# A change to a kernel

A Trainium2 kernel in raw Bass. Each change is traced through the code before it is run; then its result is given, and at the end why.

## The inputs

From the reference program:

~~~python
D_MODEL = 2048
BATCH = 1
SEQ = 256
DEPTH = 1
CHUNK = 64
D_MIX = D_MODEL
D_CONV = D_MIX // 2
D_MLSTM = D_MIX - D_CONV
CONV_K = 3
M_HEADS = 8
M_HEAD_DIM = D_MLSTM // M_HEADS
D_IN = 3 * D_CONV + 4 * D_MLSTM + 2 * M_HEADS
PEER_HEADS = 8
N_KEYS = 128
N_EXPERTS = N_KEYS * N_KEYS
PEER_TOPK = 16
PEER_QDIM = 256
PEER_HALF = PEER_QDIM // 2
PEER_BLOCK = 128
ALPHA = (2 * DEPTH) ** 0.25
BETA = (8 * DEPTH) ** -0.25
LN_EPS = 1e-5
Q_BLOCK = 128
D_MIX_2 = D_MODEL
HGRN_WIDTH = D_MIX_2 // 2
HGRN_DK = 128
HGRN_HEADS = HGRN_WIDTH // HGRN_DK
HGRN_DV = HGRN_WIDTH // HGRN_HEADS
FOX_WIDTH = D_MIX_2 - HGRN_WIDTH
FOX_HEAD_DIM = 128
FOX_HEADS = FOX_WIDTH // FOX_HEAD_DIM
D_FF = ((8 * D_MODEL // 3 + 255) // 256) * 256
CONV_WIDTH = 3
EPS = 1e-6
FOX_GATE_BIAS_OFFSET = 2.0
IN_SIZES = (HGRN_HEADS * HGRN_DK, HGRN_HEADS * HGRN_DK, HGRN_WIDTH, HGRN_WIDTH,
            FOX_WIDTH, FOX_WIDTH, FOX_WIDTH, FOX_HEADS)
D_IN_2 = sum(IN_SIZES)
def setup_inputs(seed=0):
    out = dict(first_inputs(seed))
    for name, value in second_inputs(seed + 1).items():
        if name != "x":
            out[name + "_2"] = value
    return out
def setup_inputs(seed=0):
    import zlib
    import numpy as np
    out = dict(_drawn_inputs(seed))
    spreads = {}
    factors = {'ln_in_b': 2.806,
     'conv_b': 8.0,
     'mh_norm_g': 4.107,
     'ln1_b': 3.117,
     'ln2_b': 3.267,
     'norm1_gain_2': 2.834,
     'hgrn_norm_gain_2': 7.79,
     'fox_gate_bias_2': 3.011,
     'norm2_gain_2': 11.127,
     'ffn_conv_b_2': 31.701,
     'final_norm_gain_2': 21.442}
    for name, (base, spread) in spreads.items():
        noise = np.random.default_rng([zlib.crc32(name.encode()), seed]).standard_normal(out[name].shape)
        drawn = base * np.exp(spread * noise) if base else spread * noise
        out[name] = __import__('jax').numpy.asarray(drawn.astype(out[name].dtype))
    for name, factor in factors.items():
        out[name] = (out[name] * factor).astype(out[name].dtype)
    return out
~~~

## The kernel

This version passes the check below. Parts that the changes do not touch are left out, as marked.

~~~python
from contextlib import ExitStack
import concourse.bass as bass
from concourse import mybir
F32 = mybir.dt.float32
F32R = mybir.dt.float32r
I32 = mybir.dt.int32
U32 = mybir.dt.uint32
ALU = mybir.AluOpType
ACT = mybir.ActivationFunctionType
AX = mybir.AxisListType.X
ds = bass.ds
P = 128
T = 256
TB = T // P
D = 2048
DC = D // P
W = 512
UC = 4
UNITS = DC // UC
H = 8
# ... lines 21 to 26 left out
FPAIRS = FF // W
NEXP = 16384
NKEY = 128
TOPK = 16
ALPHA = 2.0 ** 0.25
LN_EPS = 1e-5
RMS_EPS = 1e-6
LOWEST = -3.0e38
# ... lines 35 to 40 stand in the diff
def wait_alone(eng, sem, value, passed):
    eng.wait_ge(sem, value).then_inc(passed, 1)
class Chain:
    def __init__(self, eng, sem, passed):
        self.eng, self.sem, self.passed, self.n, self.reg, self.per = eng, sem, passed, 0, None, 0
    def __call__(self, instruction, *signals):
        self.n += 1
        instruction.then_inc(self.sem, 1)
        value = self.n if self.reg is None else self.reg * self.per + self.n
        for s in signals:
            self.eng.wait_ge(self.sem, value).then_inc(s, 1)
        if not signals and self.reg is None:
            self.eng.wait_ge(self.sem, value)
        elif not signals:
            wait_alone(self.eng, self.sem, value, self.passed)
    def enter(self, reg, first, per):
        self.reg, self.per, self.at = reg, per, self.n
        self.n -= first * per
    def leave(self, first, trips):
        made = self.n + first * self.per - self.at
        assert made == self.per, f"the loop's body makes {made} links"
        self.n = self.at + trips * self.per
        self.reg = None
# ... lines 64 to 67 left out
def build(nc, inp, out, ctx):
    def sem(name):
        return ctx.enter_context(nc.semaphore(name))
    class S:
        x_in = sem("x_in")
        norm_in = sem("norm_in")
# ... lines 74 to 82 left out
        pool_passed = sem("pool_passed")
# ... lines 84 to 89 left out
        tm_ready = sem("tm_ready")
        xt_ps = sem("xt_ps")
        xt_hi = sem("xt_hi")
        xt_lo = sem("xt_lo")
# ... lines 94 to 124 left out
        scores_cp = sem("scores_cp")
# ... lines 126 to 128 left out
        dot_done = sem("dot_done")
        dots_ready = sem("dots_ready")
        gelu_ready = sem("gelu_ready")
        ew_ready = sem("ew_ready")
        diag_ready = sem("diag_ready")
# ... lines 134 to 141 stand in the diff
        f_ready = sem("f_ready")
        lnf_ready = sem("lnf_ready")
        b_ready = sem("b_ready")
# ... lines 145 to 175 left out
        final = sem("final")
# ... lines 177 to 180 left out
    def at(name, kb, shape, dt=F32):
        return nc.alloc_sbuf_tensor_at(name, [P, *shape], dt, offset=base + int(kb * K))
# ... lines 183 to 185 left out
    XH = at("XH", 64, [DC, T], F32R)
    XL = at("XL", 80, [DC, T], F32R)
    RES = at("RES", 96, [TB, D])
    MIX = at("MIX", 112, [DC, T])
    GAIN = at("GAIN", 112, [D])
    BIAS = at("BIAS", 120, [D])
    ident = at("ident", 128, [P])
# ... lines 193 to 201 left out
    SM = 137.25
# ... lines 203 to 205 left out
    mv = at("mv", SM + 0.75, [TB, 2])
    rstd = at("rstd", SM + 0.8125, [TB])
    msq = at("msq", SM + 0.84375, [TB])
# ... lines 209 to 218 left out
    PH = 139
# ... lines 220 to 238 left out
    HS = PH + 66.5
# ... lines 240 to 244 left out
    hr = at("hr", HS + 0.625, [H])
    nmax = at("nmax", HS + 0.75, [2, TB])
    psum_ = at("psum_", HS + 0.8125, [2, TB])
    stats = at("stats", HS + 0.875, [TB, 4, 6])
# ... lines 249 to 268 left out
    KE = at("KE", PH + 54.5, [NCH - 1, DH])
    E2 = at("E2", PH + 24, [2, 384])
    PM2 = at("PM2", PH + 27, [2, 384])
# ... lines 272 to 278 stand in the diff
    best = at("best", TK + 2, [2, TOPK])
    bidx = at("bidx", TK + 2.125, [2, TOPK], U32)
# ... lines 281 to 293 left out
    vidx = at("vidx", TK + 3.375, [2, TOPK], U32)
    dots = at("dots", TK + 3.5, [2, TOPK])
    acts = at("acts", TK + 3.625, [2, TOPK])
    ew = at("ew", TK + 3.75, [2, TOPK])
# ... lines 298 to 307 stand in the diff
    al = [at(f"al{k}", PH + 50 + k, [T], F32R) for k in range(2)]
    PS = ctx.enter_context(nc.psum_tensor("PS", [P, 8, 512], F32))
    raw_full = [sem(f"raw_full{k}") for k in range(UNITS)]
    hi_full = [sem(f"hi_full{k}") for k in range(2)]
    lo_full = [sem(f"lo_full{k}") for k in range(2)]
    w_free = [sem(f"w_free{k}") for k in range(2)]
    evac = [sem(f"evac{k}") for k in range(2)]
    u_full = [sem(f"u_full{k}") for k in range(RING)]
    v_full = [sem(f"v_full{k}") for k in range(RING)]
    def w_view(w):
        return w[0].rearrange("(c p) n -> p c n", p=P)
    def load_unit(sp, s, u, src):
        if not (isinstance(s, int) and s == 0):
            sp.wait_ge(lo_full[u % 2], (s - 1) * 2 + u // 2 + 1)
        sp.dma_start(raw[u][:], src).then_inc(raw_full[u], 16)
    def split_hi(act, s, u):
        act.wait_ge(raw_full[u], (s + 1) * 16)
        if not (isinstance(s, int) and s == 0 and u < 2):
            act.wait_ge(w_free[u % 2], s * 2 + u // 2)
        act.copy(wh[u % 2][:], raw[u][:]).then_inc(hi_full[u % 2], 1)
    def split_lo(dve, s, u):
        dve.wait_ge(hi_full[u % 2], s * 2 + u // 2 + 1)
        dve.tensor_tensor(wl[u % 2][:], raw[u][:], wh[u % 2][:].bitcast(F32),
                          ALU.subtract).then_inc(lo_full[u % 2], 1)
    def slab_ready(eng, s):
        eng.wait_ge(w_free[1], s * 2 + 2)
    def lead(eng, split, s0):
        split(eng, s0, 0)
        split(eng, s0, 1)
# ... lines 337 to 356 left out
    def pe_slab(pe, half, buf, cm, events=None, slab=None, x_in=None):
        if not (isinstance(half, int) and half == 0):
            pe.wait_ge(evac[buf], half)
        for u in range(UNITS):
# ... lines 361 to 363 left out
            mm_unit(pe, u, buf, cm).then_inc(w_free[u % 2], 1)
            for f in (events or {}).get((slab, u), ()):
                f()
    def mm_unit(pe, u, buf, cm):
        k = u % 2
        if cm:
            o = cm_out(buf)
            for t in range(4):
                for c in range(UC):
                    x = slice(t * P, t * P + P)
                    d = u * UC + c
                    first = u == 0 and c == 0 and t % 2 == 0
                    pe.matmul(o[:, t, :], wh[k][:, c, x], XH[:, d, :], start=first, stop=False,
                              skip_group_check=True)
                    pe.matmul(o[:, t, :], wh[k][:, c, x], XL[:, d, :], start=False, stop=False,
                              skip_group_check=True)
                    m = pe.matmul(o[:, t, :], wl[k][:, c, x], XH[:, d, :], start=False,
                                  stop=d == DC - 1, skip_group_check=True)
            return m
        o = tm_out(buf)
        for tb in range(TB):
            y = slice(tb * P, tb * P + P)
            for c in range(UC):
                d = u * UC + c
                pe.matmul(o[:, tb, :], XH[:, d, y], wh[k][:, c, :], start=d == 0, stop=False,
                          skip_group_check=True)
                pe.matmul(o[:, tb, :], XH[:, d, y], wl[k][:, c, :], start=False, stop=False,
                          skip_group_check=True)
                m = pe.matmul(o[:, tb, :], XL[:, d, y], wh[k][:, c, :], start=False,
                              stop=d == DC - 1, skip_group_check=True)
# ... lines 394 to 418 stand in the diff
    def mix_lo(dve, n, g):
        dve.wait_ge(S.mix_hi, 4 * n + g + 1)
        dve.tensor_tensor(XL[:, 4 * g:4 * g + 4, :], MIX[:, 4 * g:4 * g + 4, :],
                          XH[:, 4 * g:4 * g + 4, :].bitcast(F32), ALU.subtract).then_inc(S.mix_lo, 1)
# ... lines 423 to 426 left out
    def _(sp):
        def row(v, n):
            return v.partition_broadcast(P)
        for tb in range(TB):
            sp.dma_start(RES[:, tb, :], inp["x"][0].rearrange("(b p) d -> b p d", p=P)[tb]).then_inc(S.x_in, 16)
        sp.dma_start(GAIN[:], row(inp["ln_in_g"], D)).then_inc(S.norm_in, 16)
        sp.dma_start(BIAS[:], row(inp["ln_in_b"], D)).then_inc(S.norm_in, 16)
        sp.wait_ge(S.stage_clear, 1)
        sp.dma_start(stage[0:24, 0, :], inp["conv_w"][0].rearrange("j (c p) -> (j c) p", p=P)).then_inc(S.stage_in, 16)
        sp.dma_start(stage[24:32, 0, :], inp["conv_b"][0].rearrange("(c p) -> c p", p=P)).then_inc(S.stage_in, 16)
        sp.dma_start(stage[32:48, 0, :], inp["hgrn_lb_param_2"].rearrange("l (c p) -> (l c) p", p=P)).then_inc(S.stage_in, 16)
# ... lines 438 to 441 left out
        sp.dma_start(stage[FC:2 * FC, 2, :], inp["ffn_conv_b_2"][0].rearrange("(c p) -> c p", p=P)).then_inc(S.stage_in, 16)
        sp.dma_start(bgate[:], row(inp["b_gate"][0], 16)).then_inc(S.small_in, 16)
        sp.dma_start(fbias[:], row(inp["fox_gate_bias_2"][0], H)).then_inc(S.small_in, 16)
        sp.dma_start(hgain[:], row(inp["hgrn_norm_gain_2"][0], DH)).then_inc(S.small_in, 16)
        sp.dma_start(mhg[:], row(inp["mh_norm_g"][0], HW)).then_inc(S.small_in, 16)
        w_in = w_view(inp["w_in"])
        sp.dma_start(wg_raw[:], w_in[:, :, 14 * W:14 * W + 16]).then_inc(S.small_in, 16)
        def stream(s0, w, c0, n):
            if s0 == 0:
                for u in range(UNITS):
                    load_unit(sp, 0, u, w[:, u * UC:(u + 1) * UC, c0:c0 + W])
                s0, c0, n = 1, c0 + W, n - 1
            with sp.Fori(0, n) as i:
                for u in range(UNITS):
                    load_unit(sp, i + s0, u, w[:, u * UC:(u + 1) * UC, ds(i * W + c0, W)])
        stream(0, w_in, 6 * W, 6)
        stream(6, w_in, 2 * W, 4)
        stream(10, w_in, 0, 2)
        stream(12, w_in, 12 * W, 2)
        stream(S_OUT, w_view(inp["w_out"]), 0, 2)
        sp.wait_ge(S.mix_lo, 4)
        sp.dma_start(GAIN[:], row(inp["ln1_g"][0], D)).then_inc(S.norm_in, 16)
        sp.dma_start(BIAS[:], row(inp["ln1_b"][0], D)).then_inc(S.norm_in, 16)
        keys = inp["peer_keys"][0].rearrange("h q n c -> (h q) n c")
        for n in range(2 * H):
            sp.dma_start(KR[:, n, :], keys[n]).then_inc(S.keys_in, 16)
        stream(S_OUT + 2, w_view(inp["w_out"]), 2 * W, 2)
        stream(S_WQ, w_view(inp["peer_wq"]), 0, 4)
# ... lines 470 to 481 stand in the diff
        stream(S_IN2 + 2, w_in2, 0, 2)
        stream(S_IN2 + 4, w_in2, 4 * W, 2)
        stream(S_IN2 + 6, w_in2, 8 * W, 6)
        stream(S_IN2 + 12, w_in2, 6 * W, 2)
        w_out2 = w_view(inp["w_out_2"])
        def load_out(j):
            for u in range(UNITS):
                r = (u + UNITS // 2) % UNITS * UC
                load_unit(sp, S_OUT2 + j, u, w_out2[:, r:r + UC, j * W:(j + 1) * W])
# ... lines 491 to 493 left out
        sp.dma_start(GAIN[:], row(inp["norm2_gain_2"][0], D)).then_inc(S.norm_in, 16)
        load_out(2)
        load_out(3)
        wgt, wup = w_view(inp["w_ffn_gate_2"]), w_view(inp["w_ffn_up_2"])
        with sp.Fori(0, FPAIRS) as i:
# ... lines 499 to 505 left out
        sp.wait_ge(S.tm_ready, 8)
        sp.dma_start(GAIN[:], row(inp["final_norm_gain_2"], D)).then_inc(S.norm_in, 16)
        for tb in range(TB):
            sp.wait_ge(S.final, tb + 1)
            sp.dma_start(out[0].rearrange("(b p) d -> b p d", p=P)[tb], RES[:, tb, :]).then_inc(S.stored, 16)
        sp.wait_ge(S.stored, 16 * TB)
    @block.gpsimd
    def _(pool):
        link = Chain(pool, S.pool_chain, S.pool_passed)
# ... lines 515 to 532 left out
        def gather(buf, idx, k, table, sem):
            pool.indirect_dma_start(buf[:], None, table, bass.IndirectOffsetOnAxis(ap=idx[:, k:k + 1], axis=0),
                                    ).then_inc(sem, 16)
        def u_row(s, tb, k, first):
            if not (first and k < RING):
                wait_alone(pool, S.dot_done, s * TOPK + k - RING + 1, S.pool_passed)
            gather(ub[k % RING], uidx[:, tb, :], k, inp["peer_u"][0], u_full[k % RING])
        def v_row(s, tb, k, first):
            if first and k == 0:
                pool.wait_ge(w_free[1], 2 * S_WQ + 8)
            if not (first and k < RING):
                wait_alone(pool, S.v_done, s * TOPK + k - RING + 1, S.pool_passed)
            gather(vb[k % RING], vidx[:, tb, :], k, inp["peer_v"][0], v_full[k % RING])
        def step(s, tb, first=False):
            wait_alone(pool, S.uidx_ready, s + 1, S.pool_passed)
            for k in range(TOPK):
                u_row(s, tb, k, first)
                if not first:
                    v_row(s - 1, 1 - tb, k, isinstance(s, int) and s == 1)
        step(0, 0, True)
        step(1, 1)
        with pool.Fori(1, H) as i:
# ... lines 555 to 561 stand in the diff
        def root(n, x):
            act.wait_ge(S.square_ready, n + 1)
            act.activation(x, x, ACT.Sqrt).then_inc(S.root_ready, 1)
        root(0, rstd[:])
        act.wait_ge(S.small_in, 80)
        act.copy(wg_h[:], wg_raw[:]).then_inc(S.wg_hi, 1)
        lead(act, split_hi, S_IN)
        x_hi(act, 0)
        def q_out(dst, scale):
            def f(s):
                slab_ready(act, s)
                act.activation(dst[:, 4 * (s % 2):4 * (s % 2) + 4, :], cm_out(s % 2), ACT.Copy,
                               scale=scale).then_inc(evac[s % 2], 1)
            return f
        def v_out(s):
            slab_ready(act, s)
            act.copy(VX[:, :, 4 * (s % 2):4 * (s % 2) + 4, 0:DH],
# ... lines 579 to 635 left out
        x_hi(act, 1)
        def pq_out(s):
            slab_ready(act, s)
            j = s - S_WQ
            act.copy(PQ[:, 4 * j:4 * j + 4, :], cm_out(s % 2)).then_inc(evac[s % 2], 1)
        def scores_out(q):
            for tb in range(TB):
                n = TB * q + tb
                act.wait_ge(S.score_ps, n + 1)
                act.copy(SC[:, tb, 2 * q:2 * q + 2, :, :],
                         PS[:, 4 + n % 4, :].rearrange("p (h c k) -> p h c k", h=2, c=2)).then_inc(S.scores_cp, 1)
        def soft(n, par):
            act.wait_ge(S.soft_arg, n + 1)
            act.activation(eexp[:], tops[:], ACT.Exp, bias=nmx[:, 0:1], accum_out=esum[:]).then_inc(S.soft_exp, 1)
        act.wait_ge(S.tm_ready, 4)
        run_slabs(act, split_hi, S_WQ, 4, plan(
            each(pq_out, S_WQ, 4),
# ... lines 653 to 663 stand in the diff
        soft(1, 1)
# ... lines 665 to 678 stand in the diff
        def part(x, j):
            return x[:, 4 * j:4 * j + 4, :]
        def f_out(s):
# ... lines 682 to 693 left out
        def gq_out(s):
            slab_ready(act, s)
            j = s % 2
            act.activation(part(G_Q, j), cm_out(j), ACT.Copy, scale=SCALE).then_inc(evac[j], 1)
            act.wait_ge(S.ke_arg, j + 1)
            act.activation(part(G_E, j), part(G_E, j), ACT.Exp).then_inc(S.expe_ready, 1)
        def nb_exp(j):
            act.wait_ge(S.q_decayed, j + 1)
            act.activation(part(G_K, j), part(G_B, j), ACT.Exp, scale=-1.0).then_inc(S.expnb_ready, 1)
        def fqk_out(dst, scale):
            def f(s):
                slab_ready(act, s)
                act.wait_ge(S.k_decayed, 2)
                act.activation(part(dst, s % 2), cm_out(s % 2), ACT.Copy, scale=scale).then_inc(evac[s % 2], 1)
            return f
        def tm_copy(dst):
            def f(s):
                slab_ready(act, s)
                act.copy(dst[:, :, W * (s % 2):W * (s % 2) + W], tm_out(s % 2)).then_inc(evac[s % 2], 1)
# ... lines 713 to 722 left out
        def g_step(n):
            if n < H:
# ... lines 725 to 729 left out
                act.copy(KE[CHUNK:P, 1, :], kt[CHUNK:P, 0, :]).then_inc(S.g_ke, 1)
            if n >= 2:
                act.wait_ge(S.g_o, n - 1)
                act.copy(GO[:, n - 2, :, :], PS[:, 7, 0:T].rearrange("p (b d) -> p b d", b=TB)).then_inc(S.g_ocp, 1)
        def a_step(n):
            if 2 <= n < H + 2:
# ... lines 736 to 739 left out
                act.copy(PM2[:, g % 2, :], PS[:, 5, 0:384]).then_inc(S.a_pTcp, 1)
# ... lines 741 to 749 left out
        run_slabs(act, split_hi, S_IN2, 14, plan(
            [(j, 3, lambda j=j: outs2[j](S_IN2 + j)) for j in range(13)],
            [(0, 1, wf_split), (*slot(GATES2), a_gates)],
            [(1 + j, 0, lambda j=j: f_log(j)) for j in range(2)],
# ... lines 754 to 760 stand in the diff
        slab_ready(act, S_OUT2 - 1)
        act.wait_ge(S.mix_a, H)
        mix_hi(act, 0)
        split_hi(act, S_OUT2, 1)
# ... lines 765 to 767 left out
        mix_hi(act, 2)
        turned_out(S.g_turn, 1)
        act.wait_ge(S.mix_y, 4)
# ... lines 771 to 777 stand in the diff
            if not (isinstance(n, int) and n == 0):
                act.wait_ge(S.ff_up, n)
            for t in range(4):
                w2 = cols[:, 2, ds(n * 4 + t, 1)] if not isinstance(n, int) else cols[:, 2, 4 * n + t:4 * n + t + 1]
                b = cols[:, 2, ds(n * 4 + t + FC, 1)] if not isinstance(n, int) else cols[:, 2, FC + 4 * n + t:FC + 4 * n + t + 1]
                a = act.activation(FY[:, t, :], cm_out(0)[:, t, :], ACT.Identity, bias=b, scale=w2)
# ... lines 784 to 787 left out
        def ff_pair(n, s, first=False):
            for u in range(2 if first else 0, UNITS):
                split_hi(act, s, u)
            split_hi(act, s + 1, 0)
            split_hi(act, s + 1, 1)
            gate_conv(n, s)
            split_hi(act, s + 1, 2)
            gate_silu(n)
            split_hi(act, s + 1, 3)
        ff_pair(0, S_FF, True)
        with act.Fori(1, FPAIRS) as i:
            ff_pair(i, i * 2 + S_FF)
        act.wait_ge(S.ff_up, FPAIRS)
        def down_hi(j, s):
            for u in range(UNITS):
                split_hi(act, s, u)
                act.copy(ah[u % 2][:], FA[:, ds(j * UNITS + u, 1), :].rearrange("p o n -> p (o n)")
                         if not isinstance(j, int) else FA[:, j * UNITS + u, :]).then_inc(S.ah_full, 1)
# ... lines 806 to 812 stand in the diff
        def inverse_root(n, x, src, eps):
            dve.tensor_scalar(x, src, eps, None, ALU.add).then_inc(S.square_ready, 1)
            dve.wait_ge(S.root_ready, n + 1)
            link(dve.reciprocal(x, x))
        def row_stats(tb, q):
            return dve.bn_stats(stats[:, tb, q, :], RES[:, tb, q * W:(q + 1) * W])
        def moments():
# ... lines 820 to 826 stand in the diff
            for tb in range(TB):
                link(dve.scalar_tensor_tensor(RES[:, tb, :], RES[:, tb, :], mv[:, tb, 0:1], GAIN[:],
# ... lines 829 to 840 stand in the diff
            link(dve.tensor_tensor(msq[:], msq[:], mv[:, :, 1], ALU.add))
            inverse_root(n, rstd[:], msq[:], RMS_EPS)
            dve.wait_ge(S.norm_in, norms_in)
            for tb in range(TB):
                dve.scalar_tensor_tensor(dst[:, tb, :], RES[:, tb, :], rstd[:, tb:tb + 1], GAIN[:],
                                         ALU.mult, ALU.mult).then_inc(ready, 1)
        def x_lead(n, s0):
            split_lo(dve, s0, 0)
            x_lo(dve, n, 0, 5)
            split_lo(dve, s0, 1)
            x_lo(dve, n, 5, 8)
        for tb in range(TB):
            dve.wait_ge(S.x_in, 32)
            for q in range(4):
                a = row_stats(tb, q)
        link(a)
        layer_norm(0, 32, S.tm_ready)
# ... lines 858 to 860 left out
        dve.tensor_tensor(wg_l[:], wg_raw[:], wg_h[:].bitcast(F32), ALU.subtract).then_inc(S.wg_lo, 1)
# ... lines 862 to 893 left out
        def m_gates():
# ... lines 895 to 900 left out
            dve.scalar_tensor_tensor(GP1[:, :, 32:32 + H], glog[:, :, H:16], 0.0, gln[:, :, H:16], ALU.min,
                                     ALU.subtract).then_inc(S.gates_tm, 1)
# ... lines 903 to 966 left out
        def res_add(scale):
            def f(s):
# ... lines 969 to 971 left out
                link(dve.scalar_tensor_tensor(r, r, scale, tm_out(s % 2), ALU.mult, ALU.add), evac[s % 2])
                dve.wait_ge(evac[s % 2], s // 2 + 1)
                for tb in range(TB):
                    a = row_stats(tb, q)
# ... lines 976 to 978 left out
        def bound_arg():
            link(dve.tensor_tensor(lbm[:], cols[:, 0, 32:40], cols[:, 0, 40:48], ALU.max))
            dve.tensor_tensor(lb0[:], cols[:, 0, 32:40], lbm[:], ALU.subtract)
            link(dve.tensor_tensor(lb1[:], cols[:, 0, 40:48], lbm[:], ALU.subtract), S.lb_arg)
        def bound():
            dve.wait_ge(S.lb_exp, 2)
            link(dve.tensor_tensor(lbs[:], lb0[:], lb1[:], ALU.add))
            link(dve.reciprocal(lbs[:], lbs[:]))
            link(dve.tensor_tensor(lb[:], lb0[:], lbs[:], ALU.mult))
            link(dve.tensor_scalar(omlb[:], lb[:], -1.0, 1.0, ALU.mult, ALU.add))
# ... lines 989 to 995 stand in the diff
            link(dve.match_replace(spare, dst[:, 0:8], vals, LOWEST))
            link(dve.max(dst[:, 8:16], spare))
            link(dve.max_index(idx[:, 8:16], dst[:, 8:16], spare))
        def route_keys(n, tb, h):
            src = SC[:, tb, ds(h, 1), :, :].rearrange("p o a k -> p (o a) k") if not isinstance(h, int) else SC[:, tb, h, :, :]
            link(dve.tensor_copy(sc[:], src))
            for a in range(2):
                top16(sc[:, a, :], sc2[:, a, :], best[:, a, :], bidx[:, a, :])
            link(dve.tensor_copy(bidf[:], bidx[:]))
            link(dve.tensor_tensor(cand[:], bcast(best[:, 0, :].unsqueeze(2), [TOPK, TOPK]),
                                   bcast(best[:, 1, :].unsqueeze(1), [TOPK, TOPK]), ALU.add))
        def route_pairs(n, tb):
            if not (isinstance(n, int) and n == 0):
                wait_alone(dve, S.soft_exp, n, S.dve_passed)
            c1, c2 = cand[:].rearrange("p a b -> p (a b)"), cand2[:].rearrange("p a b -> p (a b)")
            top16(c1, c2, tops[:], topj[:])
            dve.tensor_scalar(nmx[:], tops[:, 0:1], -1.0, None, ALU.mult).then_inc(S.soft_arg, 1)
            dve.tensor_scalar(tij[:, 0, :], topj[:], 4, None, ALU.logical_shift_right)
            link(dve.tensor_scalar(tij[:, 1, :], topj[:], 15, None, ALU.bitwise_and))
            link(dve.tensor_copy(tijf[:], tij[:]))
            for a in range(2):
                link(dve.tensor_tensor(hot[:, a, :, :], bcast(iota_f[:].unsqueeze(1), [TOPK, TOPK]),
                                       bcast(tijf[:, a, :].unsqueeze(2), [TOPK, TOPK]), ALU.is_equal))
                link(dve.tensor_tensor(hot[:, a, :, :], hot[:, a, :, :],
                                       bcast(bidf[:, a, :].unsqueeze(1), [TOPK, TOPK]), ALU.mult))
            link(dve.tensor_reduce(eids[:], hot[:], AX, ALU.add))
            link(dve.scalar_tensor_tensor(eidf[:], eids[:, 0, :], float(NKEY), eids[:, 1, :], ALU.mult, ALU.add))
            dve.tensor_copy(uidx[:, tb, :], eidf[:]).then_inc(S.uidx_ready, 1)
            dve.wait_ge(S.soft_exp, n + 1)
            link(dve.reciprocal(rsum[:], esum[:]))
            link(dve.tensor_scalar(gate[:, tb, :], eexp[:], rsum[:, 0:1], None, ALU.mult))
        def dot_rows(n, tb, k0=0, k1=TOPK):
            if k0 == 0:
                dve.tensor_copy(vidx[:, tb, :], uidx[:, tb, :])
            for k in range(k0, k1):
                dve.wait_ge(u_full[k % RING], (n * (TOPK // RING) + k // RING + 1) * 16)
                dve.tensor_tensor_reduce(ub[k % RING][:], ub[k % RING][:], RES[:, tb, :], 1.0, 0.0, ALU.mult,
                                         ALU.add, dots[:, tb, k:k + 1]).then_inc(S.dot_done, 1)
            if k1 == TOPK:
                dve.wait_ge(S.dot_done, (n + 1) * TOPK).then_inc(S.dots_ready, 1)
        def weights(n, tb):
# ... lines 1037 to 1044 stand in the diff
            dve.wait_ge(S.scores_cp, 1)
            route_keys(0, 0, 0)
        run_slabs(dve, split_lo, S_WQ, 4, plan(
            [(1, 2, first_keys), (1, 3, lambda: route_pairs(0, 0))],
            [(2 + k // 4, k % 4, lambda k=k: dot_rows(0, 0, k, k + 1)) for k in range(EARLY)]))
        dve.wait_ge(S.scores_cp, 2)
# ... lines 1051 to 1074 stand in the diff
            dve.wait_ge(S.wf_hi, 1)
            dve.tensor_tensor(wf_l[:], wf_raw[:], wf_h[:].bitcast(F32), ALU.subtract).then_inc(S.wf_lo, 1)
        def clear():
# ... lines 1078 to 1082 left out
        def f_fix(j):
            dve.wait_ge(evac[j], S_IN2 // 2 + 1)
            for h in range(4 * j, 4 * j + 4):
                a = dve.tensor_scalar(G_F[:, h, :], G_F[:, h, :], omlb[:, h:h + 1], lb[:, h:h + 1], ALU.mult, ALU.add)
            link(a, S.f_ready)
        def f_cumulate(j):
            dve.wait_ge(S.lnf_ready, j + 1)
            for h in range(4 * j, 4 * j + 4):
                a = dve.tensor_tensor_scan(G_B[:, h, :], smask[:], G_E[:, h, :], 0.0, ALU.mult, ALU.add)
            link(a, S.b_ready)
        def q_fix(j):
# ... lines 1094 to 1100 left out
            dve.wait_ge(evac[j], S_IN2 // 2 + 2)
# ... lines 1102 to 1109 left out
        def a_gates():
# ... lines 1111 to 1116 left out
            dve.scalar_tensor_tensor(GP2[:, :, 0:H], glog[:, :, 0:H], 0.0, gln[:, :, 0:H], ALU.min,
                                     ALU.subtract).then_inc(S.gates_tm, 1)
# ... lines 1119 to 1126 left out
        def g_step(n):
            if n >= 1:
# ... lines 1129 to 1134 left out
                for c in (1, 2):
                    link(dve.scalar_tensor_tensor(ST[:, c, :], ST[:, c - 1, :], dcay[:, h, c:c + 1],
                                                  PS[:, 6, c * P:c * P + P], ALU.mult, ALU.add))
# ... lines 1138 to 1143 left out
        def g_norm(tb):
# ... lines 1145 to 1148 left out
            link(b)
            for h in range(H):
                b = dve.bn_aggr(hmv[:, h, :], hstat[:, h, :])
# ... lines 1152 to 1158 stand in the diff
            dve.wait_ge(evac[half], S_OUT2 // 2)
            for tb in range(TB):
                hh = GO[:, 4 * half:4 * half + 4, tb, :]
                gg = G_G[:, tb, half * W:(half + 1) * W].rearrange("p (h d) -> p h d", d=DH)
                a = dve.tensor_tensor(hh, hh, gg, ALU.mult)
            link(a, S.g_y)
        def a_step(n):
            if n < H:
# ... lines 1167 to 1170 left out
                for a, tb in ((0, 0), (P, 1), (2 * P, 1)):
                    b = dve.scalar_tensor_tensor(E2[:, e, a:a + P], PS[:, 4, a:a + P], bcol[:, tb, h:h + 1],
                                                 maskneg[:, a:a + P], ALU.add, ALU.add)
# ... lines 1174 to 1185 left out
        run_slabs(dve, split_lo, S_IN2, 14, plan(
# ... lines 1187 to 1196 left out
        split_lo(dve, S_OUT2, 0)
        mix_lo(dve, 1, 0)
        split_lo(dve, S_OUT2, 1)
        g_gate(1)
        mix_lo(dve, 1, 1)
# ... lines 1202 to 1208 stand in the diff
                cols[:, a[0], 4 * n + t + a[1]:4 * n + t + a[1] + 1]
        def gate_taps(n):
            dve.wait_ge(S.ff_y, n + 1)
            for back, place in ((1, (1, FC)), (2, (1, 0))):
                for t in range(4):
                    a = dve.scalar_tensor_tensor(FY[:, t, back:], cm_out(0)[:, t, 0:T - back], col(place, n, t),
                                                 FY[:, t, back:], ALU.mult, ALU.add)
# ... lines 1216 to 1223 left out
        def ff_pair(n, s, first=False):
            if not first:
# ... lines 1226 to 1241 left out
        def down_lo(j, s):
            for u in range(UNITS):
                split_lo(dve, s, u)
                dve.wait_ge(S.ah_full, j * UNITS + u + 1)
                dve.tensor_tensor(al[u % 2][:], FA[:, ds(j * UNITS + u, 1), :].rearrange("p o n -> p (o n)")
                                  if not isinstance(j, int) else FA[:, j * UNITS + u, :],
                                  ah[u % 2][:].bitcast(F32), ALU.subtract).then_inc(S.al_full, 1)
        down_lo(0, S_DOWN)
        with dve.Fori(1, NDOWN) as i:
# ... lines 1251 to 1253 left out
        for tb in range(TB):
            for b in range(4):
                r = RES[:, tb, b * W:(b + 1) * W]
                a = dve.tensor_tensor(r, r, PS[:, 4 * tb + b, :], ALU.add)
            link(a)
# ... lines 1259 to 1273 stand in the diff
                y = slice(tb * P, tb * P + P)
                o = PS[:, 6, tb * width:(tb + 1) * width]
                for d in range(DC):
                    pe.matmul(o, XH[:, d, y], h[:, d, :], start=d == 0, stop=False)
                    pe.matmul(o, XH[:, d, y], l[:, d, :], start=False, stop=False)
                    m = pe.matmul(o, XL[:, d, y], h[:, d, :], start=False, stop=d == DC - 1)
            m.then_inc(S.gate_ps, 1)
        def gates_turn(n, src):
            pe.wait_ge(S.gates_tm, n + 1)
            for tb in range(TB):
                m = pe.transpose(PS[:, 7, tb * P:tb * P + P], src[:, tb, :], ident[:])
            m.then_inc(S.gates_T, 1)
        def gates_return(n, src):
            pe.wait_ge(S.gates_cm, n + 1)
            for tb in range(TB):
                m = pe.transpose(PS[:, 6, tb * P:tb * P + P], src[:, tb * P:tb * P + P], ident[:])
# ... lines 1290 to 1345 left out
        def scores(q):
            pe.wait_ge(evac[q % 2], (S_WQ + q) // 2 + 1)
            for tb in range(TB):
                n = TB * q + tb
                if n >= 4:
                    pe.wait_ge(S.scores_cp, n - 3)
# ... lines 1352 to 1356 left out
        for s in range(S_WQ, S_WQ + 4):
            pe_slab(pe, s // 2, s % 2, True, wq_events, s - S_WQ, (S.xt_lo, 13) if s == S_WQ else None)
        scores(3)
        pe.wait_ge(S.scores_cp, 8)
        def v_rows(n, tb, start=False):
            for k in range(TOPK):
                pe.wait_ge(v_full[k % RING], (n * (TOPK // RING) + k // RING + 1) * 16)
                pe.wait_ge(S.diag_ready, n * TOPK + k + 1)
                for b in range(4):
                    m = pe.matmul(PS[:, 4 * tb + b, :], diag[:, k, :], vb[k % RING][:, b * W:(b + 1) * W],
                                  start=start and k == 0, stop=False, skip_group_check=True)
# ... lines 1368 to 1380 stand in the diff
                pe.wait_ge(S.g_ke, h + 1)
                if h == 0:
                    pe.wait_ge(S.c_ready, 1)
                    pe.wait_ge(evac[0], S_IN2 // 2 + 3)
                    pe.wait_ge(evac[1], S_IN2 // 2 + 3)
# ... lines 1386 to 1391 left out
            if n >= 2:
# ... lines 1393 to 1397 left out
                for tb in range(TB):
                    o = PS[:, 7, tb * P:tb * P + P]
                    pe.matmul(o, AT[:, g % 2, tb, :], G_V[:, tb, g * DH:(g + 1) * DH], start=True, stop=True,
                              skip_group_check=True)
# ... lines 1402 to 1421 left out
        def a_step(n):
# ... lines 1423 to 1430 left out
            if n < H:
                if n == 0:
                    pe.wait_ge(evac[0], S_IN2 // 2 + 5)
                    pe.wait_ge(evac[1], S_IN2 // 2 + 5)
# ... lines 1435 to 1441 left out
            if n >= 3:
# ... lines 1443 to 1445 left out
                pe.wait_ge(evac[g // 4], S_IN2 // 2 + 6)
# ... lines 1447 to 1450 left out
                pe.matmul(PS[:, 6, P:T], FV[:, 1, v], PM2[:, e, T:384], start=False, stop=True,
                          skip_group_check=True).then_inc(S.a_out, 1)
# ... lines 1453 to 1472 left out
        def down(j, s, first=False):
            for u in range(UNITS):
# ... lines 1475 to 1484 left out
                m.then_inc(w_free[k], 1)
# ... lines 1486 to 1490 left out
        pe.wait_ge(w_free[1], 2 * (S_DOWN + NDOWN))
# ... lines 1492 to 1510 left out
~~~

## The check

Each version is built for the chip and then run in the instruction-level simulator with its race detector on. The run must end, and the outputs must be finite and agree with the reference within bounds. A version can fail by a data race, a semaphore race, a deadlock, NaN or inf, wrong values, a read of memory that it has not written, or a refusal by the build. The simulator fills memory that was never written with NaN and refuses most reads of bytes that still belong to an earlier tile. The race detector takes semaphore waits and drains, with what follows from them, as order. Queue order serves between TensorE's matmuls and transposes, except in the row-tile case below; on another engine it does not order a compute instruction's write after an earlier compute instruction's read, whatever the distance. It also counts as data races, when nothing orders them, two engines on one PSUM bank and 32-partition quadrant, reads included; two matmuls from different row tiles of one tiling mode into one bank and quadrant; and two Pool instructions in which different Q7 cores both read or both write the same 16 partitions, the cores being counted from each operand's start partition. A wait on an engine's compute instruction covers its earlier compute instructions. Most reads of SBUF or PSUM bytes last written under another tensor's name are refused, padding included.

## Change 1, to the kernel above

~~~diff
--- before.py
+++ after.py
@@ -35,6 +35,9 @@
 SCALE = float(DH) ** -0.5
 RING = 4
 EARLY = 8
+LAST = 2 * H - 1
+DVE_ROWS = (5, 7, 9, 11, 13, 15)
+PE_ROWS = tuple(k for k in range(TOPK) if k not in DVE_ROWS)
 S_IN, S_OUT, S_WQ, S_IN2, S_OUT2, S_FF, S_DOWN = 0, 14, 18, 22, 36, 40, 62
 NDOWN = FC // UC
 GATES2, HEADS2, ATTN = 7, 11, 43
@@ -134,8 +137,7 @@
         v_done = sem("v_done")
         acc_done = sem("acc_done")
         ffsum = sem("ffsum")
-        ln2_done = sem("ln2_done")
-        nrm = sem("nrm")
+        v_added = sem("v_added")
         nrm_used = sem("nrm_used")
         lb_arg = sem("lb_arg")
         lb_exp = sem("lb_exp")
@@ -272,7 +274,7 @@
     PQ = at("PQ", 112, [DC, T])
     KR = at("KR", PH, [DC, P])
     KX = at("KX", PH + 50.5, [DC, P])
-    SC = at("SC", PH + 32, [TB, H + 1, 2, NKEY])
+    SC = at("SC", PH + 32, [TB, H, 2, NKEY])
     TK = PH + 58.5
     sc = at("sc", TK, [2, NKEY])
     sc2 = at("sc2", TK + 1, [2, NKEY])
@@ -298,10 +300,11 @@
     cand = at("cand", TK + 4, [TOPK, TOPK])
     cand2 = at("cand2", TK + 5, [TOPK, TOPK])
     hot = at("hot", TK + 6, [2, TOPK, TOPK])
-    diag = at("diag", 120, [TOPK, P])
+    diag = at("diag", PH + 50.5, [TOPK, P])
+    GAIN3 = at("GAIN3", 56, [D])
     ub = [at(f"ub{k}", PH + 8 * k, [D]) for k in range(RING)]
     vb = [at(f"vb{k}", 64 + 8 * k, [D]) for k in range(RING)]
-    NRM = at("NRM", PH, [TB, D])
+    NRM = at("NRM", PH + 32, [TB, D])
     FA = at("FA", PH, [FC, T])
     FY = at("FY", PH + 44, [4, T])
     ah = [at(f"ah{k}", PH + 48 + k, [T], F32R) for k in range(2)]
@@ -394,25 +397,24 @@
         return m
     def bank4(b):
         return PS[:, b, :].rearrange("p (c n) -> p c n", n=P)
-    def turn_x(pe, n, src):
-        for g in range(8):
-            tb, q = g // 4, g % 4
+    def turn_x(pe, n, src, tbs=(0, 1)):
+        for tb in tbs:
             pe.wait_ge(S.tm_ready, 2 * n + tb + 1)
-            if g >= 4:
-                pe.wait_ge(S.xt_lo, 8 * n + g - 3)
-            for c in range(4):
-                m = pe.transpose(bank4(4 + g % 4)[:, c, :], src[:, tb, (4 * q + c) * P:(4 * q + c + 1) * P], ident[:])
-            m.then_inc(S.xt_ps, 1)
+            for q in range(4):
+                for c in range(4):
+                    m = pe.transpose(bank4(4 * tb + q)[:, c, :], src[:, tb, (4 * q + c) * P:(4 * q + c + 1) * P],
+                                     ident[:])
+                m.then_inc(S.xt_ps, 1)
     def x_part(x, g):
         return x[:, 4 * (g % 4):4 * (g % 4) + 4, (g // 4) * P:(g // 4 + 1) * P]
-    def x_hi(act, n):
-        for g in range(8):
+    def x_hi(act, n, g0=0, g1=8):
+        for g in range(g0, g1):
             act.wait_ge(S.xt_ps, 8 * n + g + 1)
-            act.copy(x_part(XH, g), bank4(4 + g % 4)).then_inc(S.xt_hi, 1)
+            act.copy(x_part(XH, g), bank4(g)).then_inc(S.xt_hi, 1)
     def x_lo(dve, n, g0=0, g1=8):
         for g in range(g0, g1):
             dve.wait_ge(S.xt_hi, 8 * n + g + 1)
-            dve.tensor_tensor(x_part(XL, g), bank4(4 + g % 4), x_part(XH, g).bitcast(F32),
+            dve.tensor_tensor(x_part(XL, g), bank4(g), x_part(XH, g).bitcast(F32),
                               ALU.subtract).then_inc(S.xt_lo, 1)
     def mix_hi(act, g):
         act.copy(XH[:, 4 * g:4 * g + 4, :], MIX[:, 4 * g:4 * g + 4, :]).then_inc(S.mix_hi, 1)
@@ -470,12 +472,13 @@
         w_in2 = w_view(inp["w_in_2"])
         for u in range(UNITS):
             load_unit(sp, S_IN2, u, w_in2[:, u * UC:(u + 1) * UC, 2 * W:3 * W])
-        sp.wait_ge(S.ffsum, 8)
+        sp.wait_ge(S.scores_cp, 8)
         sp.dma_start(GAIN[:], row(inp["ln2_g"][0], D)).then_inc(S.norm_in, 16)
         sp.dma_start(BIAS[:], row(inp["ln2_b"][0], D)).then_inc(S.norm_in, 16)
+        sp.wait_ge(w_free[1], 2 * S_IN2)
+        sp.dma_start(GAIN3[:], row(inp["norm1_gain_2"][0], D)).then_inc(S.norm_in, 16)
+        sp.wait_ge(S.ffsum, 8)
         sp.dma_start(wf_raw[:], w_in2[:, :, 14 * W:14 * W + H]).then_inc(S.wf_in, 16)
-        sp.wait_ge(S.ln2_done, 2)
-        sp.dma_start(GAIN[:], row(inp["norm1_gain_2"][0], D)).then_inc(S.norm_in, 16)
         with sp.Fori(0, 1) as i:
             for u in range(UNITS):
                 load_unit(sp, i + S_IN2 + 1, u, w_in2[:, u * UC:(u + 1) * UC, ds(i * W + 3 * W, W)])
@@ -555,7 +558,13 @@
             for tb in range(TB):
                 step(i * 2 + tb, tb)
         for k in range(TOPK):
-            v_row(2 * H - 1, 1, k, False)
+            if k < RING:
+                wait_alone(pool, S.dot_done, (LAST + 1) * TOPK - RING + k + 1, S.pool_passed)
+            elif k - RING in DVE_ROWS:
+                wait_alone(pool, S.v_added, DVE_ROWS.index(k - RING) + 1, S.pool_passed)
+            else:
+                wait_alone(pool, S.v_done, LAST * TOPK + PE_ROWS.index(k - RING) + 1, S.pool_passed)
+            gather(ub[k % RING], vidx[:, LAST % 2, :], k, inp["peer_v"][0], v_full[k % RING])
     @block.scalar
     def _(act):
         link = Chain(act, S.act_chain, S.act_passed)
@@ -653,11 +662,11 @@
             [(q + 1, 1, lambda q=q: scores_out(q)) for q in range(3)],
             [(1, 3, lambda: soft(0, 0))]))
         scores_out(3)
-        def weigh(n, tb, first=False):
+        def weigh(n, tb, first=False, rows=range(TOPK)):
             act.wait_ge(S.dots_ready, n + 1)
             act.activation(acts[:, tb, :], dots[:, tb, :], ACT.Gelu).then_inc(S.gelu_ready, 1)
             act.wait_ge(S.ew_ready, n + 1)
-            for k in range(TOPK):
+            for k in rows:
                 if not first:
                     act.wait_ge(S.v_done, (n - 1) * TOPK + k + 1)
                 act.activation(diag[:, k, :], ident[:], ACT.Copy, scale=ew[:, tb, k:k + 1]).then_inc(S.diag_ready, 1)
@@ -665,14 +674,19 @@
         weigh(0, 0, True)
         soft(2, 0)
         weigh(1, 1)
-        with act.Fori(1, H) as i:
+        with act.Fori(1, H - 1) as i:
             for tb in range(TB):
                 soft(i * 2 + tb + 1, 1 - tb)
                 weigh(i * 2 + tb, tb)
-        lead(act, split_hi, S_IN2)
-        root(4, rstd[:])
-        root(5, rstd[:])
-        x_hi(act, 2)
+        soft(LAST, 1)
+        weigh(LAST - 1, 0)
+        weigh(LAST, 1, rows=PE_ROWS)
+        split_hi(act, S_IN2, 0)
+        split_hi(act, S_IN2, 1)
+        for tb in range(TB):
+            root(4 + 2 * tb, rstd[:, tb:tb + 1])
+            root(5 + 2 * tb, rstd[:, tb:tb + 1])
+            x_hi(act, 2, 4 * tb, 4 * tb + 4)
         def wf_split():
             act.wait_ge(S.wf_in, 16)
             act.copy(wf_h[:], wf_raw[:]).then_inc(S.wf_hi, 1)
@@ -754,7 +768,7 @@
             [(2 + j, 1, lambda j=j: b_exp(j)) for j in range(2)],
             [(3 + j, 0, lambda j=j: nb_exp(j)) for j in range(2)],
             [(*slot(HEADS2 + n), lambda n=n: g_step(n)) for n in range(H + 2)],
-            [(10, 2, lambda: root(6, hr[:])), (10, 3, lambda: root(7, hr[:]))],
+            [(10, 2, lambda: root(8, hr[:])), (10, 3, lambda: root(9, hr[:]))],
             [(*divmod(ATTN + n, UNITS), lambda n=n: a_step(n)) for n in range(H + 2)],
             [(13, 2, lambda: turned_out(S.g_turn, 0))]))
         split_hi(act, S_OUT2, 0)
@@ -771,7 +785,7 @@
         mix_hi(act, 3)
         run_slabs(act, split_hi, S_OUT2, 4, {})
         lead(act, split_hi, S_FF)
-        root(8, rstd[:])
+        root(10, rstd[:])
         x_hi(act, 3)
         def gate_conv(n, s):
             slab_ready(act, s)
@@ -806,7 +820,7 @@
         down_hi(0, S_DOWN)
         with act.Fori(1, NDOWN) as i:
             down_hi(i, i + S_DOWN)
-        root(9, rstd[:])
+        root(11, rstd[:])
     @block.vector
     def _(dve):
         link = Chain(dve, S.dve_chain, S.dve_passed)
@@ -820,7 +834,7 @@
             for tb in range(TB):
                 a = dve.bn_aggr(mv[:, tb, :], stats[:, tb, :, :])
             link(a)
-        def layer_norm(n, norms_in, ready, again=False):
+        def layer_norm(n, norms_in, ready):
             moments()
             inverse_root(n, rstd[:], mv[:, :, 1], LN_EPS)
             dve.wait_ge(S.norm_in, norms_in)
@@ -829,12 +843,6 @@
                                               ALU.subtract, ALU.mult))
                 link(dve.scalar_tensor_tensor(RES[:, tb, :], RES[:, tb, :], rstd[:, tb:tb + 1], BIAS[:],
                                               ALU.mult, ALU.add), ready)
-                if again:
-                    dve.wait_ge(ready, tb + 1)
-                    for q in range(4):
-                        a = row_stats(tb, q)
-            if again:
-                link(a)
         def rms_norm(n, dst, norms_in, ready):
             moments()
             link(dve.tensor_tensor(msq[:], mv[:, :, 0], mv[:, :, 0], ALU.mult))
@@ -989,7 +997,6 @@
         run_slabs(dve, split_lo, S_OUT, 4, plan(each(res_add(ALPHA), S_OUT, 4), [(1, 1, bound_arg), (2, 1, bound)]))
         layer_norm(3, 64, S.tm_ready)
         x_lead(1, S_WQ)
-        link(dve.memset(SC[:, :, H, :, :], 0.0))
         def top16(vals, spare, dst, idx):
             link(dve.max(dst[:, 0:8], vals))
             dve.max_index(idx[:, 0:8], dst[:, 0:8], vals)
@@ -1037,8 +1044,9 @@
             dve.wait_ge(S.gelu_ready, n + 1)
             dve.tensor_tensor(ew[:, tb, :], acts[:, tb, :], gate[:, tb, :], ALU.mult).then_inc(S.ew_ready, 1)
         def expert_step(n, tb, h_next, done=0):
-            route_keys(n + 1, 1 - tb, h_next)
-            route_pairs(n + 1, 1 - tb)
+            if h_next is not None:
+                route_keys(n + 1, 1 - tb, h_next)
+                route_pairs(n + 1, 1 - tb)
             dot_rows(n, tb, done)
             weights(n, tb)
         def first_keys():
@@ -1051,24 +1059,57 @@
         expert_step(0, 0, 0, EARLY)
         dve.wait_ge(S.scores_cp, 8)
         expert_step(1, 1, 1)
-        with dve.Fori(1, H) as i:
+        with dve.Fori(1, H - 1) as i:
             link.enter(i, 1, 50)
             for tb in range(TB):
                 expert_step(i * 2 + tb, tb, i + tb)
-        link.leave(1, H - 1)
-        dve.wait_ge(S.v_done, 2 * H * TOPK)
-        dve.wait_ge(S.acc_done, 1)
-        for tb in range(TB):
+        link.leave(1, H - 2)
+        expert_step(LAST - 1, 0, H - 1)
+        expert_step(LAST, 1, None)
+        def last_row(k):
+            dve.wait_ge(v_full[k % RING], (LAST * (TOPK // RING) + k // RING + 1) * 16)
+            link(dve.scalar_tensor_tensor(RES[:, 1, :], ub[k % RING][:], ew[:, 1, k:k + 1], RES[:, 1, :],
+                                          ALU.mult, ALU.add), S.v_added)
+        def second_norms(tb, scale):
             for b in range(4):
                 r = RES[:, tb, b * W:(b + 1) * W]
-                dve.scalar_tensor_tensor(r, r, ALPHA, PS[:, 4 * tb + b, :], ALU.mult, ALU.add).then_inc(S.ffsum, 1)
+                dve.scalar_tensor_tensor(r, r, scale, PS[:, 4 * tb + b, :], ALU.mult, ALU.add).then_inc(S.ffsum, 1)
             dve.wait_ge(S.ffsum, 4 * tb + 4)
             for b in range(4):
                 a = row_stats(tb, b)
-        link(a)
-        layer_norm(4, 96, S.ln2_done, True)
-        rms_norm(5, NRM, 112, S.tm_ready)
-        x_lead(2, S_IN2)
+            link(a)
+            link(dve.bn_aggr(mv[:, tb, :], stats[:, tb, :, :]))
+            r1 = rstd[:, tb:tb + 1]
+            inverse_root(4 + 2 * tb, r1, mv[:, tb, 1:2], LN_EPS)
+            dve.wait_ge(S.norm_in, 112)
+            link(dve.scalar_tensor_tensor(RES[:, tb, :], RES[:, tb, :], mv[:, tb, 0:1], GAIN[:],
+                                          ALU.subtract, ALU.mult))
+            link(dve.scalar_tensor_tensor(RES[:, tb, :], RES[:, tb, :], r1, BIAS[:], ALU.mult, ALU.add))
+            for b in range(4):
+                a = row_stats(tb, b)
+            link(a)
+            link(dve.bn_aggr(mv[:, tb, :], stats[:, tb, :, :]))
+            m1 = msq[:, tb:tb + 1]
+            link(dve.tensor_tensor(m1, mv[:, tb, 0:1], mv[:, tb, 0:1], ALU.mult))
+            link(dve.tensor_tensor(m1, m1, mv[:, tb, 1:2], ALU.add))
+            inverse_root(5 + 2 * tb, r1, m1, RMS_EPS)
+            dve.scalar_tensor_tensor(NRM[:, tb, :], RES[:, tb, :], r1, GAIN3[:], ALU.mult,
+                                     ALU.mult).then_inc(S.tm_ready, 1)
+        link(dve.tensor_scalar(RES[:, 1, :], RES[:, 1, :], ALPHA, None, ALU.mult))
+        dve.wait_ge(S.v_done, LAST * TOPK)
+        second_norms(0, ALPHA)
+        for k in DVE_ROWS[:2]:
+            last_row(k)
+        x_lo(dve, 2, 0, 4)
+        for k in DVE_ROWS[2:]:
+            last_row(k)
+        dve.wait_ge(S.acc_done, 1)
+        second_norms(1, 1.0)
+        split_lo(dve, S_IN2, 0)
+        x_lo(dve, 2, 4, 5)
+        dve.wait_ge(S.tm_ready, 6)
+        split_lo(dve, S_IN2, 1)
+        x_lo(dve, 2, 5, 8)
         dve.wait_ge(S.xt_lo, 24)
         dve.engine_nop().then_inc(S.nrm_used, 1)
         def wf_split():
@@ -1152,7 +1193,7 @@
             link(b)
             link(dve.tensor_tensor(hr[:], hmv[:, :, 0], hmv[:, :, 0], ALU.mult))
             link(dve.tensor_tensor(hr[:], hr[:], hmv[:, :, 1], ALU.add))
-            inverse_root(6 + tb, hr[:], hr[:], RMS_EPS)
+            inverse_root(8 + tb, hr[:], hr[:], RMS_EPS)
             link(dve.tensor_tensor(hh, hh, bcast(hr[:].unsqueeze(2), [H, DH]), ALU.mult))
             link(dve.tensor_tensor(hh, hh, bcast(hgain[:].unsqueeze(1), [H, DH]), ALU.mult))
         def g_gate(half):
@@ -1202,7 +1243,7 @@
         mix_lo(dve, 1, 2)
         mix_lo(dve, 1, 3)
         run_slabs(dve, split_lo, S_OUT2, 4, plan(each(res_add(1.0), S_OUT2, 4)))
-        rms_norm(8, NRM, 128, S.tm_ready)
+        rms_norm(10, NRM, 128, S.tm_ready)
         x_lead(3, S_FF)
         def col(a, n, t):
             return cols[:, a[0], ds(n * 4 + (t + a[1]), 1)] if not isinstance(n, int) else \
@@ -1259,15 +1300,16 @@
             for b in range(4):
                 a = row_stats(tb, b)
         link(a)
-        rms_norm(9, RES, 144, S.final)
+        rms_norm(11, RES, 144, S.final)
     @block.tensor
     def _(pe):
         pe.wait_ge(S.ident_ready, 1)
         pe.wait_ge(S.stage_in, 7 * 16)
+        turn_x(pe, 0, RES)
+        pe.wait_ge(S.xt_lo, 4)
         for a in range(3):
             m = pe.transpose(PS[:, 3, a * P:a * P + P], stage[:, a, :], ident[:])
         m.then_inc(S.cols_ps, 1)
-        turn_x(pe, 0, RES)
         def gate_logits(width, h, l, ready):
             pe.wait_ge(ready, 1)
             for tb in range(TB):
@@ -1368,13 +1410,22 @@
                 m.then_inc(S.v_done, 1)
         v_rows(0, 0, True)
         v_rows(1, 1, True)
-        with pe.Fori(1, H) as i:
+        with pe.Fori(1, H - 1) as i:
             for tb in range(TB):
                 v_rows(i * 2 + tb, tb)
-        pe.wait_ge(S.v_done, 2 * H * TOPK)
+        v_rows(LAST - 1, 0)
+        for j, k in enumerate(PE_ROWS):
+            if j == 6:
+                turn_x(pe, 2, NRM, (0,))
+            pe.wait_ge(v_full[k % RING], (LAST * (TOPK // RING) + k // RING + 1) * 16)
+            pe.wait_ge(S.diag_ready, LAST * TOPK + j + 1)
+            for b in range(4):
+                m = pe.matmul(PS[:, 4 + b, :], diag[:, k, :], ub[k % RING][:, b * W:(b + 1) * W],
+                              start=False, stop=False, skip_group_check=True)
+            m.then_inc(S.v_done, 1)
+        pe.wait_ge(S.v_done, LAST * TOPK + len(PE_ROWS))
         pe.nop().then_inc(S.acc_done, 1)
-        pe.wait_ge(S.ffsum, 8)
-        turn_x(pe, 2, NRM)
+        turn_x(pe, 2, NRM, (1,))
         def g_step(n):
             if 1 <= n <= H:
                 h = n - 1
~~~

### Trace

1. The diff in order.
- Constants: LAST=15, DVE_ROWS=(5,7,9,11,13,15), PE_ROWS=(0,1,2,3,4,6,8,10,12,14).
- Semaphores: `v_added` replaces `ln2_done` and `nrm`.
- Memory: SC loses its ninth head; diag moves from 120 to PH+50.5; GAIN3 at 56; NRM at PH+32.
- `turn_x`, `x_hi`, `x_lo`: eight banks, one per g; the `xt_lo` waits go.
- SP: GAIN/BIAS wait on `scores_cp` 8; GAIN3 on `w_free[1]` 44.
- Pool: the last 16 v rows are gathered into `ub`, signalling `v_full`.
- ACT: loop to H-1, tail with PE_ROWS, roots 4 to 7 per token block, later roots renumbered.
- DVE: `h_next=None`, `last_row`, `second_norms`, a new order of splits and `x_lo`.
- PE: stage transposes after `turn_x` 0; last step over PE_ROWS with half a `turn_x` at j==6.

2. Memory. SC is 2*8*2*128*4 = 16 KiB, PH+32 to PH+48. Is head 8 still read? Loop trips i=1..6 call `route_keys` with `i + tb`, at most 7; then `expert_step(LAST - 1, 0, H - 1)` uses 7, and the last call skips routing. No read reaches head 8. NRM covers the same 16 KiB and is written after the last linked SC copy.
diag fills PH+50.5 to PH+58.5, exactly KX's range and ending at TK. ACT writes it after `scores_out(3)` has waited for `score_ps` 8, so the score matmuls have finished with KX.

3. GAIN3 covers 56..64 KiB, just under XH. `wl` is not printed, but `dve.wait_ge(S.tm_ready, 6)` before `split_lo(dve, S_IN2, 1)` fits `wl[1]` there. `w_free[1]` gains 2 per slab, so 44 means slabs 0..21 are read. `norm_in` sums to 32, 64, 96, 112: the wait for 112 needs all seven DMAs. GAIN and BIAS overlay PQ, whose readers are done at `scores_cp` 8.

4. Chain count. Each `top16` makes 4 links; `route_keys` makes 1+8+1+1=11 and `route_pairs` 4+1+1+4+1+1+1+1=14. Two calls make 50, so `link.enter(i, 1, 50)` and `leave(1, H - 2)` agree over six trips.

5. ACT counts. The loop reaches soft 14 and weigh 13; then soft 15, weigh 14, weigh 15. `diag_ready` reaches 240+10, matching PE's `LAST * TOPK + j + 1`. Diag k is overwritten for step 15 after `v_done` >= 224+k+1, which is step 14's row k. Roots 4..7 follow the DVE's `inverse_root` order, and 8..11 match their later callers.

6. Does the interleaved tail deadlock? DVE needs `v_done` 240 for `second_norms(0)`; PE reaches it in `v_rows(14)`. Roots 4 and 5 come after weigh 15, which needs only step 14 from PE. PE rows 0,1,2,3,4,6 need gathers up to k=6, whose slots depend on step 15's dots and, of the tail's rows, on PE rows 0..2 only. `turn_x` for block 0 then needs `tm_ready` 5, given before DVE takes rows 5 and 7. Gather 9 waits for `v_added` 1, gather 11 for 2, both given before `x_lo(dve, 2, 0, 4)`. No cycle here.

7. PSUM. Transposes of block 0 go to banks 0..3, which `second_norms(0)` has read before `tm_ready` 5; row matmuls run in 4..7. Block 1's transposes write 4..7 after `tm_ready` 6, which follows the reads in `second_norms(1)`. The Trainium skill says `first_mm` clears bits only over its own bank and quadrants, so banks 4..7 keep their sums during the first half.
At the start, the stage transposes write bank 3 after `xt_lo` 4, so `x_lo` g=3 has read it. Where the `cols_ps` reader stands relative to `x_lo` is left out; nothing is concluded.

8. `last_row` reads `ew[:, 1, k]`. Is the DVE's own write of it complete? `weights` only signals `ew_ready`, but the linked `RES[:, 1, :]` scaling follows, and the wait on that covers earlier DVE instructions. `dot_rows` has also waited for `dot_done` 256, so RES may be scaled. This closes.

9. Pool's tail, slots. For k<4 it waits `dot_done` >= 256-4+k+1: 253 for k=0, which is step 15's u row 12, the last user of `ub[0]`. The `vidx` copy precedes those dots. The buffer is free and the index ready. k=4 waits `v_done` 241, row 0's matmul; k=9 waits `v_added` 1, row 5. The buffers themselves are sound.

10. Pool's tail, semaphores. The gather signals `v_full[k % RING]`, which the preceding gathers into `vb` also signal. Does anything make `v_full[0]` reach step 14's final value before row (15,0) is issued?
In `step(15)` the order is u(15,12), v(14,12), u(15,13), v(14,13), and so on to v(14,15). v(14,12) is awaited by PE as `v_full[0]` >= (14*4+3+1)*16 = 960, starting from 944. The removed `v_row(15, 1, 0)` waited `v_done` >= 15*16-4+1 = 237, which is step 14's row 12 consumed; that put the 960 wait before the next increment.
The new wait is `dot_done` 253. It needs only u(15,12), a different DMA on `u_full[0]`, issued before v(14,12).

11. Does an indirect path supply the missing order? v(14,15), the last gather in step 15, waits `v_done` >= 236, row 11. The DVE dots of step 15 follow `weights(14)`, hence `gelu_ready` 15 from ACT's weigh 14, itself after weigh 13, whose strongest wait is `v_done` 12*16+16 = 208. None of these reaches 237.
The Trainium skill's DMA page says DMAs through one queue are not ordered in completion, and that two DMAs in flight on one semaphore can let a wait pass before the earlier has landed. So v(14,12) and v(15,0) can both be raising `v_full[0]` while PE waits for 960; partial counts from both can meet it, and PE may then read `vb[0]` early. k=1,2,3 have the same form: waits of 254, 255, 256 on `dot_done` do not show rows 13, 14, 15 of step 14 landed.

12. From k=4 the waits are on consumers of the same slot in step 15, each of which has waited on `v_full`, so the defect covers only the four rows where the ring changes buffer.

13. Weighing. Memory, counts, banks and the tail's cycle check hold in the printed lines. The unordered `v_full` increments are structural, present on every schedule as a missing order, and the first thing the detector should object to. The forecast is a semaphore race; the left-out `cols_ps` reader is a lesser uncertainty.

Verdict before the run: it fails with a semaphore race (chance of passing: 17 in 100).

### Result

The version failed with a data race.

~~~text
RaceCondition: Single-core race (core 0)
WRITE(vidx_161) without proper synchronization with prior op READ(vidx_161) that updates v_full3 to 896, but this WRITE only waited on v_full3 >= 880.
Prior Instruction I-1261 :  PL DMACopy out=[dt.float32@vb3_177_set:[[2048, 128], [1, 2048]]] in=[dt.float32@in_peer_v_set:[[2048, 16384], [1, 2048]], dt.uint32@vidx_161_set+31:[[32, 128], [1, 1]], R[Pool_last_index_1259]] queue=qPoolDynamic mode=Copy oob_is_err=True cce_op=AluOpType.bypass single_packet=False ant_dge_precooked=False  update:S[v_full3]+=16
Current Instruction I-4081 : DVE TensorCopy out=[dt.uint32@vidx_161_set+16:[[32, 128], [1, 16]]] in=[dt.uint32@uidx_160_set+16:[[32, 128], [1, 16]]] 
~~~

## Trying a fix

The prior read is gather (13,15): offset 31 is `vidx[:, 1, 15]`, and 896 = (13*4+3+1)*16. The current write is step 15's copy of `uidx` into `vidx[:, 1, :]`; its 880 is row 11's count on `v_full3`. Until the change, `route_pairs` in `expert_step(n)` waited for `soft(n + 1)`, issued after `weigh(n - 1)` had waited for `v_done` (n-1)*16. `expert_step(LAST, 1, None)` skips that; `weights(14)` carries only 208, and u(14,15) is issued before v(13,15). The copy needs `v_done` 224, supplied just before that call, since earlier copies keep their order. The Pool tail has the same slip, found in steps 10 and 11: replacing its `v_done` 237+k waits by `dot_done` lost the order of `v_full`, so both waits are needed there.

~~~diff
--- before.py
+++ after.py
@@ -561,4 +561,5 @@
             if k < RING:
                 wait_alone(pool, S.dot_done, (LAST + 1) * TOPK - RING + k + 1, S.pool_passed)
+                wait_alone(pool, S.v_done, LAST * TOPK - RING + k + 1, S.pool_passed)
             elif k - RING in DVE_ROWS:
                 wait_alone(pool, S.v_added, DVE_ROWS.index(k - RING) + 1, S.pool_passed)
@@ -1066,4 +1067,5 @@
         link.leave(1, H - 2)
         expert_step(LAST - 1, 0, H - 1)
+        dve.wait_ge(S.v_done, (LAST - 1) * TOPK)
         expert_step(LAST, 1, None)
         def last_row(k):
~~~

`v_done` 224 puts the copy after PE's wait for `v_full3` 896. Pool's 237 to 240 put each new increment after PE's wait for 960. Neither wait closes a cycle: step 13's rows need only gathers released by step 14's dots, and step 14's rows need `weigh(14)`. No link or space changes. The left-out `cols_ps` reader and the tensors sharing NRM's new place remain the main risk, so a pass is somewhat likelier than not. Chance of passing: 66 in 100.

The patched version passed the check.

The pass confirms that the two waits together remove the reported race; neither was tested alone, and nothing was run on a chip. They cure the fault. DVE's wait adds slightly more: `v_full[3]` at 896 (not run) would suffice. So does Pool's, so "both waits are needed there" is too strong: beside `dot_done`, a wait for `v_full[k]` at 960 (not run) would put each new increment after those that PE's wait counts, which is enough. Pool gives up starting its first four tail gathers before step 14's last rows are consumed. Corrections: "carries only 208": the dots carry 219, still too few. "need only gathers": PE also waits for `S.diag_ready`.

## Why change 1 failed

The deciding rule is in the check's text and the message: a write needs an order that follows from semaphore waits or drains after an earlier read of the same bytes on another queue. Before the change, the dummy routing of the last step supplied that order to these lines through `soft_exp`. A chip can be harmed: with PE late, v(13,15) would take step 15's index.

The trace in hindsight. Step 9 stopped short. "The `vidx` copy precedes those dots" is true, and it shows that the new indices are ready for their readers, but the step never asked whether block 1's old indices had been read. Step 2 noted "the last call skips routing" and drew from it only that SC's head 8 is not read; the `soft_exp` waits removed with it were not listed. Step 11 even computed "12*16+16 = 208" and compared it only with 237, not with the 224 that ends step 13.

Step 13's "first thing the detector should object to" and its forecast of a semaphore race were not borne out: the run reported a data race on `vidx`. The `v_full` fault of steps 10 and 11 follows from the printed waits and the Trainium skill's warning on two DMAs sharing a semaphore, but no run reported it. The patched version orders those increments with Pool's added `v_done` waits, so its pass does not show whether the detector would have objected.

To carry over. When a change drops a call, such as the dummy last call of a software pipeline, list the waits inside it and find which of them held a later write behind earlier reads or writes of the same bytes, here the gathers of two steps back.
